# A change to a kernel

A Trainium2 kernel in raw Bass. Each change is traced through the code before it is run; then its result is given, and at the end why.

## The inputs

From the reference program:

~~~python
D_MODEL = 1024
BATCH = 1
SEQ = 256
DEPTH = 1
N_HEADS = 8
HEAD_DIM = 64
ATTN_WIDTH = N_HEADS * HEAD_DIM
KV_RANK = 128
IDX_HEADS = 8
IDX_DIM = 64
TOPK_MAX = 256
Q_BLOCK = 128
CHUNK = 128
GMLP_GROUPS = 4
GMLP_GROUP_DIM = 128
GMLP_WIDTH = GMLP_GROUPS * GMLP_GROUP_DIM
NUM_BUCKETS = 32
MAX_DISTANCE = 128
N_GROUPS = 4
EXPERTS_PER_GROUP = 8
N_EXPERTS = N_GROUPS * EXPERTS_PER_GROUP
TOP_K_INNER = 2
D_FF_EXPERT = 256
EPS = 1e-6
IN_SIZES = (ATTN_WIDTH, KV_RANK, IDX_HEADS * IDX_DIM, IDX_DIM, IDX_HEADS, GMLP_WIDTH, GMLP_WIDTH, D_MODEL, D_MODEL)
IN_COLS = ATTN_WIDTH + KV_RANK + IDX_HEADS * IDX_DIM + IDX_DIM + IDX_HEADS + 2 * GMLP_WIDTH + 2 * D_MODEL
DEPTH_2 = 2
D_RG = D_MODEL
RG_HEADS = 8
RG_HEAD_DIM = D_RG // RG_HEADS
D_ML = D_MODEL
ML_HEADS = 4
ML_HEAD_DIM = D_ML // ML_HEADS
D_MIX = D_RG + D_ML
D_IN = 2 * D_RG + 3 * D_ML
CONV_WIDTH = 4
RG_C = 8.0
ML_CHUNK = 128
_drawn_inputs = setup_inputs
def setup_inputs(seed=0):
    out = dict(first_inputs(seed))
    for name, value in second_inputs(seed + 1).items():
        if name != "x":
            out[name + "_2"] = value
    return out
def setup_inputs(seed=0):
    import zlib
    import numpy as np
    out = dict(_drawn_inputs(seed))
    spreads = {}
    factors = {'kv_norm_g': 4.859,
     'ln_v_g': 8.0,
     'ln_v_b': 8.0,
     'b_spatial': 8.0,
     'norm2_g': 3.461,
     'router_group_b': 3.947,
     'router_expert_b': 3.647,
     'final_norm_g': 5.505,
     'norm_g_2': 8.0,
     'rg_conv_b_2': 6.334,
     'rg_w_a_2': 3.06,
     'rg_b_a_2': 8.0,
     'rg_b_x_2': 8.0,
     'ml_conv_b_2': 8.0,
     'ml_w_if_2': 8.0,
     'ml_norm_g_2': 8.0,
     'final_g_2': 2.854}
    for name, (base, spread) in spreads.items():
        noise = np.random.default_rng([zlib.crc32(name.encode()), seed]).standard_normal(out[name].shape)
        drawn = base * np.exp(spread * noise) if base else spread * noise
        out[name] = __import__('jax').numpy.asarray(drawn.astype(out[name].dtype))
    for name, factor in factors.items():
        out[name] = (out[name] * factor).astype(out[name].dtype)
    return out
~~~

## The kernel

This version passes the check below. Parts that the changes do not touch are left out, as marked.

~~~python
from contextlib import ExitStack
import numpy as np
import concourse.bass as bass
from concourse import mybir
F32 = mybir.dt.float32
ALU = mybir.AluOpType
ACT = mybir.ActivationFunctionType
AX = mybir.AxisListType
P = 128
T = 256
TT = T // P
D = 1024
KB = D // P
HEADS, HD = 8, 64
RANK = 128
TOPK = min(256, T // 4)
BUCKETS = 32
GROUPS, GDIM = 4, 128
EG, EPG = 4, 8
EXPERTS = EG * EPG
FF = 256
EPS = 1e-6
LAYERS = 2
MLH, MLD = 4, 256
TAPS = 4
PAD = TAPS - 1
XW = T + 4
VW = MLD + 1
CW = 256
RING = 6
SLOTS = 64
PAIRS = EXPERTS // 2
BIG = 1e30
MASKED, TAKEN = -1e38, -3e38
SCALE = HD ** -0.5
IDX_SCALE = (8 ** -0.5) * (64 ** -0.5)
C_Q, C_CKV, C_QI, C_KI, C_WI, C_U, C_V, C_GA, C_GB = 0, 512, 640, 1152, 1216, 1224, 1736, 2248, 3272
V_NORM, V_ADA, V_RCW, V_MCW, V_RCB, V_BA, V_BX, V_LAM = 0, 8, 32, 64, 96, 104, 112, 120
OUT_ORDER = ((0, 0), (0, 1), (1, 0), (1, 1), (0, 2), (1, 2), (0, 3), (1, 3))
MIX_BANKS = (7, 4, 0, 1)
ADA_CHUNKS = LAYERS * 3 * D // CW
ADA_LAG = 2
ADA_POOL = 17
LOG1P = [1.0 / k for k in (17, 15, 13, 11, 9, 7, 5, 3)]
class Banks:
    def __init__(self, banks, done, free):
        self.banks, self.done, self.free = banks, done, free
        self.put, self.got, self.names = 0, 0, {}
    def acquire(self, pe, name=None):
        n = self.put
        self.put += 1
        self.names[name] = n + 1
        if n >= len(self.banks):
            pe.wait_ge(self.free, n + 1 - len(self.banks))
        return self.banks[n % len(self.banks)]
    def take(self, eng):
        n = self.got
        self.got += 1
        eng.wait_ge(self.done, n + 1)
        return self.banks[n % len(self.banks)]
    def upto(self, name):
        return self.names[name]
    def bank(self, n):
        return self.banks[(n - 1) % len(self.banks)]
class Chain:
    def __init__(self, eng, sem):
        self.eng, self.sem, self.count = eng, sem, {}
    def skip(self, sem, n):
        self.count[sem.name] = self.count.get(sem.name, 0) + n
    def __call__(self, ins, sem=None):
        sem = sem or self.sem
        n = self.count.get(sem.name, 0) + 1
        self.count[sem.name] = n
        ins.then_inc(sem, 1)
        self.eng.wait_ge(sem, n)
def build(nc, a, out):
    with ExitStack() as ctx:
        def sb(name, shape):
            return ctx.enter_context(nc.sbuf_tensor(name, shape, F32))
        def sem(name):
            return ctx.enter_context(nc.semaphore(name))
        psum = [ctx.enter_context(nc.psum_tensor(f"bank{i}", [P, 512], F32)) for i in range(8)]
# ... lines 83 to 88 left out
        s0, s1, s2, s3, s4 = (sb(f"s{i}", [P, MLH * 2 * VW]) for i in range(5))
        z0, z1, s5, s6, s7 = (sb(n, [P, 2048]) for n in ("z0", "z1", "s5", "s6", "s7"))
        vaug_t = sb("vaug", [P, TT * MLH * VW])
        w4 = sb("w4", [P, 1024])
# ... lines 93 to 101 left out
        colA = sb("colA", [P, 32])
        rowsL = sb("rowsL", [P, LAYERS, P])
        rowsM = sb("rowsM", [16, LAYERS, P])
        colL = sb("colL", [P, LAYERS, P])
        colM = sb("colM", [P, LAYERS, 16])
        small = sb("small", [P, 64])
        rt_b = sb("rt_b", [1, EG + EXPERTS])
        wif = sb("wif", [P, LAYERS, 24, 8])
        bif = sb("bif", [MLH, LAYERS, 2])
        csil = sb("csil", [P, KB])
        adac = sb("adac", [P, LAYERS, 3 * KB])
        allone = sb("allone", [P, P])
        gs = sb("gs", [P, KB])
        n4 = sb("n4", [P, 2, KB])
        lam = sb("lam", [P, 5, LAYERS, KB])
        hb = sb("hb", [P, LAYERS, 2 * KB])
        rsc = sb("rsc", [MLH, 4])
        cols = sb("cols", [P, 4, MLH])
        logit = sb("logit", [P, TT, EG + EXPERTS])
        comb = sb("comb", [P, TT, EXPERTS])
        rt = sb("rt", [P, 128])
        desc = sb("desc", [P, EPG])
        m8 = sb("m8", [P, 8])
        most = ctx.enter_context(nc.sbuf_tensor("most", [P, 1], mybir.dt.int32))
        lneg, labs, lsp, ly, lt = (lam[:, i, :, :] for i in range(5))
        squares = s7[:, :].rearrange("p (t d) -> p t d", t=TT)
        xn = tmp[:, :].rearrange("p (t d) -> p t d", t=TT)
        qT = s0[:, 0:1024].rearrange("p (b t) -> p b t", b=4)
        qiT = s0[:, 1024:2048].rearrange("p (b t) -> p b t", b=4)
        kvT = s1[:, 0:1024].rearrange("p (b t) -> p b t", b=4)
        vnat = s1[:, 1024:2048].rearrange("p (s c) -> p s c", s=TT)
        biasT = s2[:, 0:2048].rearrange("p (h j) -> p h j", h=HEADS)
        idx = s3[:, 0:512].rearrange("p (t s) -> p t s", t=TT)
        maskb = s3[:, 512:1024].rearrange("p (t s) -> p t s", t=TT)
        relu = s3[:, 1024:1536].rearrange("p (b s) -> p b s", b=2)
        sc = s3[:, 1536:2048].rearrange("p (t s) -> p t s", t=TT)
        prob = [[tmp[:, 384 * i:384 * i + P], tmp[:, 384 * i + P:384 * i + 3 * P]] for i in range(2)]
        pT = s4[:, 0:768].rearrange("p (b s q) -> p b s q", b=2, s=3)
        kiT = s4[:, 768:1024]
        cT = s4[:, 1024:1280]
        ckv = s4[:, 1280:1536].rearrange("p (t r) -> p t r", t=TT)
# ... lines 143 to 147 left out
        gv = s5[:, 1024:2048].rearrange("p (t c) -> p t c", t=TT)
        gmT = s6[:, 0:1024].rearrange("p (b t) -> p b t", b=GROUPS)
        oaT = s6[:, 1024:2048].rearrange("p (b t) -> p b t", b=4)
        mgT = s7[:, :].rearrange("p (b t) -> p b t", b=KB)
        mtmp = vaug_t[:, 0:512].rearrange("p (b t) -> p b t", b=2)
        reltab = vaug_t[0:BUCKETS, 512:1024]
# ... lines 154 to 165 left out
        thg = s5[:, 1024:2048].rearrange("p (e n) -> p e n", e=2)
        sg = s6[:, 0:512]
        xg = xn
        hgT = z0[:, 0:KB * P].rearrange("p (b s) -> p b s", b=KB)
# ... lines 170 to 172 left out
        ye = z1[:, 0:D]
        combT = s7[:, 0:512].rearrange("p (q t) -> p q t", q=2)
        pick = mxp[:, 512:1024].rearrange("p (q t s) -> p q t s", q=2, t=TT)
        pickw = mxp[:, 1024:1536].rearrange("p (q t s) -> p q t s", q=2, t=TT)
        slotno = mxp[:, 1536:1536 + SLOTS]
        upto = rxp[:, 512:512 + P]
# ... lines 179 to 185 left out
        def v8(s):
            return s[:, 0:2048].rearrange("p (b t) -> p b t", b=KB)
        rxc, thr, thi, aa, tl = v8(s0), v8(s1), v8(s2), v8(s3), v8(s4)
        zr, zm = v8(z0), v8(z1)
        mc, mqT, mkT = v8(s5), v8(s6), v8(s7)
        mth = v8(tmp)
        mvT = v8(s3)
# ... lines 193 to 206 left out
        relscr = nc.dram_tensor("rel_scratch", (HEADS, 512), F32)
        relscr_ap = relscr.ap() if hasattr(relscr, "ap") else relscr
        diag = bass.AP(relscr_ap.tensor, 0, [[1, P], [512, HEADS], [1, T]])
        def bcast(ap, n):
            return bass.AP(ap.tensor, ap.offset, [[0, P], [1, n]])
        def r8(ap):
            return ap.rearrange("(k p) -> k p", p=P)
        A = Banks(psum[0:4], sem("a_done"), sem("a_free"))
        B = Banks(psum[4:8], sem("b_done"), sem("b_free"))
        slot_full = [sem(f"slot_full{i}") for i in range(RING)]
        chunk_used = sem("chunk_used")
        s_act, s_dve, s_pool = sem("act_step"), sem("dve_step"), sem("pool_step")
        S = {n: sem(n) for n in (
            "x_loaded", "rows_loaded", "small_loaded", "attn_loaded", "rel_loaded", "const_ready", "rowsL_loaded",
            "ssq_ready", "root_wanted", "root_ready", "xn_ready", "relrow_stored", "bias_loaded",
            "relu_used", "idx_masked", "sel_ready", "mask_ready", "sc_ready", "p_ready",
            "prob_ready", "ws_masked", "vln_ready", "mg_ready", "cbc_ready", "csil_ready", "gate_b_loaded",
            "exp_wanted", "exp_ready", "tanh_gate", "silu_ready", "he_ready", "gu_done",
            "gate_done", "down_done", "down_out", "gfin_loaded", "x_stored", "mod_ready", "conv_ready", "rg_gate", "rg_root_wanted",
            "rg_root", "mconv_ready", "mtanh_ready", "mc_ready", "pads_ready", "lf_wanted", "lf_ready",
            "row_wanted", "row_ready", "kw_ready", "hh_ready", "hq_ready",
            "layer_done", "sp_wanted", "sp_ready", "csil_tanh", "ln_loaded",
            "norm2_loaded", "routed", "most_ready", "slots_ready", "gather_done", "gather_ready", "combT_done",
            "combT_ready", "ye_ready", "mixed", "heT_done", "heT_ready", "down_half",
            "rg_done", "ckv_ready", "xg_ready", "ada_summed", "ada_summed_v", "zm_ready", "ident_ready", "ws_loaded")}
        def cols_of(w, c, n=CW):
            return w[:, c:c + n].rearrange("(k p) c -> p k c", p=P)
        w_in = a["w_in"][0]
        chunks = []
        def add(*parts):
            chunks.append(parts)
        full = lambda t: t[:, :].rearrange("p (k c) -> p k c", k=KB)
        def colpart(lo, n):
            return lambda t: full(t)[:, :, lo:lo + n]
        add((colpart(0, 128), cols_of(w_in, C_CKV, 128)), (colpart(128, 64), cols_of(w_in, C_KI, 64)),
            (colpart(192, 64), cols_of(w_in, C_KI, 64)))
        ada_chunks = []
        ada_left = [(l, j) for l in range(LAYERS) for j in range(3 * D // CW)]
        def add_ada(n=1):
            for _ in range(n):
                l, j = ada_left.pop(0)
                ada_chunks.append(len(chunks))
                add((full, cols_of(a["w_ada_2"][l], j * CW)))
# ... lines 250 to 261 left out
        for j in range(4):
            add((full, cols_of(a["w_out"][0], j * CW)))
            if j < 3:
                add_ada(2 if j == 2 else 1)
        assert not ada_left
        first_expert_chunk = len(chunks)
        NB1 = first_expert_chunk
        tail = []
        def addt(*parts):
            tail.append(parts)
        for l in range(LAYERS):
            wi2 = a["w_in_2"][l]
            for j in range(4):
# ... lines 275 to 298 left out
        def ada_done(n):
            return (S["ada_summed"], n + 1) if n < ADA_POOL else (S["ada_summed_v"], n + 1 - ADA_POOL)
        chunk_free = []
        @block.tensor
        def _(pe):
            state = {"n": 0, "free": 0, "ada": 0}
            def chunk(k=None):
                n = state["n"]
                state["n"] += 1
                pe.wait_ge(slot_full[n % RING], fill_value[n])
                return ring[n % RING]
            def tr(dst, src, k=P):
                return pe.transpose(dst, src, ident[0:k, 0:k])
            def transpose_x(ready, tag):
                pe.wait_ge(S["xn_ready"], ready)
                for kb in range(KB):
                    b = B.acquire(pe, f"hT{tag}{kb}")
                    for tt in range(TT):
                        m = tr(b[:, tt * P:(tt + 1) * P], xn[:, tt, kb * P:(kb + 1) * P])
                    m.then_inc(B.done, 1)
            def projT(w, m, rhs, pool, name=None, nk=KB, k0=0, tag=None):
                b = pool.acquire(pe, name)
                for kb in range(nk):
                    if tag:
                        pe.wait_ge(B.free, B.upto(f"hT{tag}{kb}"))
                    mm = pe.matmul(b[:, 0:T], w[:, (k0 + kb) * CW + m * P:(k0 + kb) * CW + (m + 1) * P], rhs[:, kb, :],
                                   start=(kb == 0), stop=(kb == nk - 1))
                mm.then_inc(pool.done, 1)
                return mm
            def used(pool=A, mm=None):
                if mm is None:
                    chunk_free.append((pool.done, pool.put))
                else:
                    state["free"] += 1
                    mm.then_inc(chunk_used, 1)
                    chunk_free.append((chunk_used, state["free"]))
            def ada_job():
                n = state["ada"]
                state["ada"] += 1
                if n < ADA_CHUNKS:
                    state["n"] += 1
                    chunk_free.append(ada_done(n))
                if n >= ADA_LAG:
                    n -= ADA_LAG
                    pe.wait_ge(*ada_done(n))
                    b = A.acquire(pe, f"ada{n}")
                    for m in range(2):
                        mm = pe.matmul(b[:, m:m + 1], adasum[:, n % 3, m * P:(m + 1) * P], allone[:, 0:1],
                                       start=True, stop=True)
                    mm.then_inc(A.done, 1)
# ... lines 349 to 432 left out
            def gate_job():
                if not gate_jobs:
                    return
                j, m = gate_jobs.pop(0)
                if m == 0:
                    gst["w"] = chunk()
                projT(gst["w"], m, hT, A, f"g{2 * j + m}")
                if m == 1:
                    used()
                    ada_job()
# ... lines 443 to 473 left out
            pe.wait_ge(S["vln_ready"], 1)
            pe.wait_ge(S["ln_loaded"], 48)
            pe.wait_ge(A.free, A.upto("wsT"))
            for g in range(GROUPS):
# ... lines 478 to 506 left out
            NR = EG + EXPERTS
# ... lines 508 to 530 left out
            def of_pair(p, k):
                n0 = E0 + k
                return n0 % RING, p * 16 + fill_value[n0]
            def loaded(w):
                pe.wait_ge(slot_full[w[0]], w[1])
                return ring[w[0]]
# ... lines 537 to 552 left out
            def gate_up_own(p):
                pe.wait_ge(S["gather_ready"], p * 2 + 2)
                for c, done in ((0, S["gate_done"]), (1, S["gu_done"])):
                    wt = [full(loaded(of_pair(p, 2 * c + par))) for par in range(2)]
                    for kb in range(KB):
                        for par in range(2):
                            half = slice(par * SLOTS, (par + 1) * SLOTS)
                            mm = pe.matmul(psum[3][half, c * FF:(c + 1) * FF], hgT[:, kb, half], wt[par][:, kb, :],
                                           start=(kb == 0), stop=(kb == KB - 1))
                            if kb == KB - 1:
                                mm.then_inc(done, 1)
# ... lines 564 to 576 left out
            def turn(p):
                pe.wait_ge(S["he_ready"], p + 1)
                for k in range(2):
                    mm = tr(psum[3][:, k * P:(k + 1) * P], he[:, k * P:(k + 1) * P])
                mm.then_inc(S["heT_done"], 1)
            def mix(p, q):
                pe.wait_ge(S["ye_ready"], p * 2 + 2)
                pe.wait_ge(S["combT_ready"], p + 1)
                for r in range(4):
                    if not isinstance(p, int) or p >= 1:
                        pe.wait_ge(S["down_out"], p * 8 + (2 * r - 6))
                    pe.matmul(psum[MIX_BANKS[r]][:, :], combT[:, q, (r // 2) * P:(r // 2 + 1) * P],
                              ye[:, (r % 2) * 512:(r % 2 + 1) * 512], start=True, stop=True) \
                        .then_inc(S["mixed"], 1)
            def pair(p, q):
                gate_up_own(p)
                if not isinstance(p, int) or p >= 1:
                    mix(p - 1, 1 - q)
                turn(p)
                if not isinstance(p, int) or p + 1 < PAIRS:
                    gather(p + 1, 1 - q)
                down_own(p)
# ... lines 599 to 641 left out
            for l in range(LAYERS):
# ... lines 643 to 666 left out
                def out_gate(j):
                    w = full(chunk())
                    for tt in range(TT):
                        b = A.acquire(pe, f"mo{l}{j}{tt}")
                        for kb in range(KB):
                            mm = pe.matmul(b[:, 0:CW], hT[:, kb, tt * P:(tt + 1) * P], w[:, kb, :],
                                           start=(kb == 0), stop=(kb == KB - 1))
                        mm.then_inc(A.done, 1)
                    used()
# ... lines 676 to 679 left out
                def headT(w, src, name):
                    for h in range(MLH):
                        b = A.acquire(pe, f"{name}{l}{h}")
                        for m in range(2):
                            for k in range(2):
                                mm = pe.matmul(b[:, m * T:(m + 1) * T], w[:, 2 * h + k, m * P:(m + 1) * P],
                                               src(2 * h + k), start=(k == 0), stop=(k == 1))
                        mm.then_inc(A.done, 1)
# ... lines 688 to 717 left out
                pe.wait_ge(A.free, A.upto(f"mv{l}3"))
                pe.wait_ge(S["gate_b_loaded"], 16 * 3 * LAYERS)
                b = B.acquire(pe, f"gr{l}")
                for k in range(0, 24, 2):
# ... lines 722 to 732 left out
                def z_job():
                    m = z_left.pop(0)
                    if m % 2 == 0:
                        zst["w"] = chunk()
                    projT(zst["w"], m % 2, hT, A, f"mz{l}{m}")
                    if m % 2:
                        used()
# ... lines 740 to 780 left out
                for n, (kh, j) in enumerate(OUT_ORDER):
# ... lines 782 to 789 left out
                    w = full(chunk())
                    yT = ymT if kh else thr
                    for tt in range(TT):
                        if kh == 0:
# ... lines 794 to 799 left out
                    if kh == 0:
                        used(mm=mm)
                    else:
                        chunk_free.append((A.done, A.upto(f"xo{l}{j}1")))
            assert state["n"] == len(nparts), state
        @block.sync
        def _(sp):
            sp.dma_start(x[:, 0, :], a["x"][0, 0:P, :]).then_inc(S["x_loaded"], 16)
            sp.dma_start(x[:, 1, :], a["x"][0, P:T, :]).then_inc(S["x_loaded"], 16)
            def load_layer_rows():
                for l in range(LAYERS):
                    for row, src in ((V_NORM, r8(a["norm_g_2"][l])), (V_ADA, r8(a["b_ada_2"][l])),
                                     (V_RCW, a["rg_conv_w_2"][l].rearrange("j (k p) -> (j k) p", p=P)),
                                     (V_MCW, a["ml_conv_w_2"][l].rearrange("j (k p) -> (j k) p", p=P)),
                                     (V_RCB, r8(a["rg_conv_b_2"][l])), (V_BA, r8(a["rg_b_a_2"][l])),
                                     (V_BX, r8(a["rg_b_x_2"][l])), (V_LAM, r8(a["rg_lambda_2"][l]))):
                        sp.dma_start(rowsL[row:row + src.shape[0], l, :], src).then_inc(S["rowsL_loaded"], 16)
                    sp.dma_start(rowsM[0:8, l, :], r8(a["ml_conv_b_2"][l])).then_inc(S["rowsL_loaded"], 16)
                    sp.dma_start(rowsM[8:16, l, :], r8(a["ml_norm_g_2"][l])).then_inc(S["rowsL_loaded"], 16)
            def load(n, parts):
                if n >= RING:
                    sp.wait_ge(*chunk_free[n - RING])
                for dst, src in parts:
                    sp.dma_start(dst(ring[n % RING]), src).then_inc(slot_full[n % RING], 16)
            for n, parts in enumerate(chunks):
                load(n, parts)
                if n == 1:
                    load_layer_rows()
            def expert_part(e, kind):
                k = 2 if kind == "w_down" else KB
                return (lambda t: t[:, :].rearrange("p (k c) -> p k c", k=k),
                        a[kind][0, e].rearrange("(k p) c -> p k c", p=P))
            kinds = (("w_gate", S["gate_done"], 1), ("w_up", S["gu_done"], 1), ("w_down", S["down_done"], 4))
            for k, (kind, _, _) in enumerate(kinds):
                for par in range(2):
                    load(E0 + 2 * k + par, [expert_part(par, kind)])
            with sp.Fori(1, PAIRS) as i:
                for k, (kind, used_sem, per_expert) in enumerate(kinds):
                    for par in range(2):
                        n0 = E0 + 2 * k + par
                        sp.wait_ge(used_sem, i * (2 * per_expert) + (par - 1) * per_expert)
                        dst, src = expert_part(i * 2 + par, kind)
                        sp.dma_start(dst(ring[n0 % RING]), src).then_inc(slot_full[n0 % RING], 16)
            for n, parts in enumerate(tail):
                load(L0 + n, parts)
            for tt in range(TT):
                sp.wait_ge(S["layer_done"], LAYERS + tt + 1)
                sp.dma_start(out[0, tt * P:(tt + 1) * P, :], xn[:, tt, :]).then_inc(S["x_stored"], 16)
            sp.wait_ge(S["x_stored"], 32)
        @block.scalar
        def _(act):
            step = Chain(act, s_act)
            f = act.activation
            def roots(n, view):
                act.wait_ge(S["root_wanted"], n)
                step(f(view, view, ACT.Sqrt), S["root_ready"])
            def sumsq():
                for tt in range(TT):
                    step(f(squares[:, tt, :], x[:, tt, :], ACT.Square, accum_out=small[:, tt:tt + 1]), S["ssq_ready"])
            def load_root_table():
                act.wait_ge(S["const_ready"], 1)
                step(f(small[:, 40:41], desc[:, 0:1], ACT.Sqrt))
            def out_copy(dst, n, func=ACT.Copy, **k):
                b = A.take(act)
                step(f(dst, b[:, 0:n], func, **k), A.free)
            ada = {"n": 0}
            def ada_job():
                n = ada["n"] - ADA_LAG
                ada["n"] += 1
                if n >= 0:
                    l, j = divmod(n, 3 * D // CW)
                    out_copy(adac[:, l, 2 * j:2 * j + 2], 2)
            for dst, src in ((rowsA[0:8, :], r8(a["norm1_g"][0])), (rowsA[8:16, :], r8(a["norm2_g"][0])),
                             (rowsA[16:17, :], a["kv_norm_g"]), (rowsA[17:25, :], r8(a["c_2"][0]))):
# ... lines 874 to 876 left out
            act.wait_ge(S["x_loaded"], 32)
            sumsq()
            roots(1, small[:, 2:4])
            act.wait_ge(B.free, B.upto("colA"))
            step(f(csil[:, :], colA[:, 17:25], ACT.Tanh, scale=0.5), S["csil_tanh"])
            for tt in range(TT):
                b = A.take(act)
# ... lines 884 to 888 left out
            roots(2, small[:, 6:8])
            act.wait_ge(S["sp_wanted"], 1)
            step(f(labs, labs, ACT.Exp, scale=-1.0), S["sp_ready"])
            for dst in (qT, qiT):
                for m in range(4):
# ... lines 894 to 919 left out
            def gate_job():
                if gates:
                    t, m = gates.pop(0)
                    out_copy(t[:, m, :], T, ACT.Tanh, scale=0.5)
                    if m % 2:
                        ada_job()
# ... lines 926 to 932 left out
                        if k >= 4:
                            act.wait_ge(A.done, A.upto(f"pT{h - 2}"))
                        step(f(prob[h % 2][tt][:, 0:ns], sc[:, tt, 0:ns], ACT.Exp, bias=rt[:, tt:tt + 1],
                               accum_out=rt[:, 2 + tt:3 + tt]), S["p_ready"])
                gate_job()
                if h >= 1:
                    g = h - 1
                    o = (g % 2) * 64
                    b = A.take(act)
                    step(f(pT[:, g % 2, :, :], b[:, 0:384].rearrange("p (s q) -> p s q", s=3), ACT.Copy), A.free)
                    b = A.take(act)
                    step(f(oaT[o:o + 64, g // 2, :], b[o:o + 64, 0:T], ACT.Copy), A.free)
            for _ in range(8):
                ada_job()
            load_root_table()
            act.wait_ge(B.free, B.upto("xo31"))
            sumsq()
            roots(4, small[:, 2:4])
            act.wait_ge(S["exp_wanted"], 1)
            step(f(rt[:, 8:8 + TT * EG], rt[:, 8:8 + TT * EG], ACT.Exp), S["exp_ready"])
            act.wait_ge(S["exp_wanted"], 2)
            step(f(rt[:, 32:32 + TT * EPG], rt[:, 32:32 + TT * EPG], ACT.Exp), S["exp_ready"])
            for _ in range(ADA_LAG):
                ada_job()
            act.wait_ge(S["most_ready"], 1)
            fullest = act.value_load(most[0:1, 0:1], min_val=0, max_val=T)
            def gathered(p, q):
                for hf in range(2):
                    act.wait_ge(S["gather_done"], p * 2 + (hf + 1))
                    f(hgT[:, 4 * hf:4 * hf + 4, :], psum[hf][:, :].rearrange("p (b s) -> p b s", b=4), ACT.Copy) \
                        .then_inc(S["gather_ready"], 1)
                act.wait_ge(S["combT_done"], p + 1)
                f(combT[:, q, :], psum[2][:, 0:T], ACT.Copy).then_inc(S["combT_ready"], 1)
            def pair(p, q):
# ... lines 967 to 972 left out
                for hf in range(2):
                    if hf == 0:
                        act.wait_ge(S["down_half"], p + 1)
                    else:
                        act.wait_ge(S["down_done"], p * 8 + 8)
                    f(ye[:, hf * 512:(hf + 1) * 512], psum[5 + hf][:, :], ACT.Copy).then_inc(S["ye_ready"], 1)
            def gate_tanh(e, par):
                act.wait_ge(S["gu_done"], e + 1)
                if isinstance(e, int) and e < 2:
                    pass
                else:
                    act.wait_ge(S["he_ready"], e - 1)
                f(thg[:, par, :], psum[par][:, :], ACT.Tanh, scale=0.5).then_inc(S["tanh_gate"], 1)
# ... lines 986 to 997 left out
                with act.Fori(1, EXPERTS // 2) as i:
                    for j in range(2):
                        gate_tanh(i * 2 + j, j)
            load_root_table()
            act.wait_ge(S["down_out"], 4 * EXPERTS)
            sumsq()
            roots(5, small[:, 2:4])
            act.wait_ge(S["xg_ready"], 2)
            for tt in range(TT):
                step(f(squares[:, tt, :], xn[:, tt, :], ACT.Square, accum_out=small[:, 8 + tt:9 + tt]), S["ssq_ready"])
            roots(6, small[:, 10:12])
            for l in range(LAYERS):
                if l == 0:
                    act.wait_ge(S["xg_ready"], 2)
                else:
                    act.wait_ge(S["layer_done"], l)
                    sumsq()
                    roots(6 + 2 * l, small[:, 2:4])
                for hf in range(2):
                    out_copy(gateB[:, hf * 512:(hf + 1) * 512], 512)
                for m in range(KB):
                    out_copy(rxv[:, m, PAD:PAD + T], T)
                for h in range(KB):
                    b = A.take(act)
                    if h == 0:
                        act.wait_ge(S["mod_ready"], l + 1)
                    step(f(thr[:, h, :], b[:, 0:T], ACT.Tanh, scale=0.5, bias=hb[:, l, h:h + 1]))
                    step(f(thi[:, h, :], b[:, T:2 * T], ACT.Tanh, scale=0.5, bias=hb[:, l, KB + h:KB + h + 1]), A.free)
                for h in range(KB):
                    step(f(aa[:, h, :], thr[:, h, :], ACT.Exp, scale=n4[:, 1, h:h + 1], bias=n4[:, 1, h:h + 1]))
                    step(f(tl[:, h, :], thr[:, h, :], ACT.Tanh, scale=n4[:, 0, h:h + 1], bias=n4[:, 0, h:h + 1]),
                         S["rg_gate"])
                def silu_part(dst, th_dst, name):
                    for m in range(KB):
                        b = A.take(act)
                        step(f(dst[:, m, :], b[:, 0:T], ACT.Copy))
                        step(f(th_dst[:, m, :], b[:, 0:T], ACT.Tanh, scale=0.5), A.free)
# ... lines 1035 to 1044 left out
                def out_gate(j):
                    for tt in range(TT):
                        out_copy(oth[:, tt, j * CW:(j + 1) * CW], CW, ACT.Tanh, scale=0.5)
# ... lines 1048 to 1076 left out
                def z_job():
                    m = z_left.pop(0)
                    b = A.take(act)
                    step(f(zm[:, m, :], b[:, 0:T], ACT.Copy))
                    if m >= 2:
                        act.wait_ge(S["zm_ready"], l * KB + m - 1)
                    step(f(zth[m % 2], b[:, 0:T], ACT.Tanh, scale=0.5), A.free)
# ... lines 1084 to 1104 left out
                        if z_left:
                            z_job()
                    if c == 0:
                        for h in range(MLH):
                            for k in range(2):
                                out_copy(caug[:, h, k, :], VW)
                act.wait_ge(S["zm_ready"], (l + 1) * KB)
                step.skip(A.free, 8)
                A.got += 8
                for c in range(TT):
                    for h in range(MLH):
                        act.wait_ge(S["hh_ready"], l * 8 + c * MLH + h + 1)
                        step(f(mth[:, 0, :], hh[:, c, h * MLD:(h + 1) * MLD], ACT.Square,
                               accum_out=small[:, 16 + c * MLH + h:17 + c * MLH + h]), S["ssq_ready"])
                roots(7 + 2 * l, small[:, 24:32])
            act.wait_ge(S["layer_done"], LAYERS)
            sumsq()
            roots(6 + 2 * LAYERS, small[:, 2:4])
        @block.vector
        def _(v):
            step = Chain(v, s_dve)
            tsc, stt, tten = v.tensor_scalar, v.scalar_tensor_tensor, v.tensor_tensor
            roots_n = {"n": 0, "ssq": 0}
            def rstd(dst, src, scale):
                roots_n["n"] += 1
                step(tsc(dst, src, scale, EPS, ALU.mult, ALU.add), S["root_wanted"])
                v.wait_ge(S["root_ready"], roots_n["n"])
                step(v.reciprocal(dst, dst))
            def norm_x():
                roots_n["ssq"] += 2
                v.wait_ge(S["ssq_ready"], roots_n["ssq"])
                rstd(small[:, 2:4], small[:, 0:2], 1.0 / D)
            def take_hT(scale, shift=None):
                for kb in range(KB):
                    b = B.take(v)
                    if shift is None:
                        step(tsc(hT[:, kb, :], b[:, 0:T], scale[:, kb:kb + 1], None, ALU.mult), B.free)
                    else:
                        step(tsc(hT[:, kb, :], b[:, 0:T], scale[:, kb:kb + 1], shift[:, kb:kb + 1], ALU.mult, ALU.add),
                             B.free)
            def log1p(dst, e, y, t):
                step(tsc(t, e, 2.0, None, ALU.add))
                step(v.reciprocal(t, t))
                step(tten(y, e, t, ALU.mult))
                step(tten(t, y, y, ALU.mult))
                step(tsc(dst, t, LOG1P[0], None, ALU.mult))
                for c in LOG1P[1:]:
                    step(stt(dst, dst, c, t, ALU.add, ALU.mult))
                step(stt(dst, dst, 1.0, y, ALU.add, ALU.mult))
                step(tsc(dst, dst, 2.0, None, ALU.mult))
            norm_x()
            for tt in range(TT):
                ins = tsc(xn[:, tt, :], x[:, tt, :], small[:, 2 + tt:3 + tt], None, ALU.mult)
                step(ins, S["xn_ready"]) if tt == 1 else step(ins)
            b = B.take(v)
            step(v.tensor_copy(colA[:, 0:25], b[:, 0:25]), B.free)
            take_hT(colA[:, 0:8])
            v.wait_ge(S["csil_tanh"], 1)
            step(stt(csil[:, :], csil[:, :], 1.0, colA[:, 17:25], ALU.add, ALU.mult))
            step(tsc(csil[:, :], csil[:, :], 0.5, None, ALU.mult), S["csil_ready"])
            v.wait_ge(A.free, A.upto("ckv1"))
            rstd(small[:, 6:8], small[:, 4:6], 1.0 / RANK)
            for tt in range(TT):
                ins = tsc(ckv[:, tt, :], ckv[:, tt, :], small[:, 6 + tt:7 + tt], None, ALU.mult)
                step(ins, S["ckv_ready"]) if tt == 1 else step(ins)
            for l in range(LAYERS):
                b = B.take(v)
                step(v.tensor_copy(colL[:, l, :], b[:, 0:P]))
                step(v.tensor_copy(colM[:, l, :], b[:, P:P + 16]), B.free)
            step(tsc(lneg, colL[:, :, V_LAM:V_LAM + KB], -1.0, None, ALU.mult))
            step(tten(labs, lneg, colL[:, :, V_LAM:V_LAM + KB], ALU.max))
            step(tsc(hb[:, :, :], colL[:, :, V_BA:V_BA + 2 * KB], 0.5, None, ALU.mult), S["sp_wanted"])
            b = B.take(v)
            step(v.tensor_copy(relrow, b[0:HEADS, :]), B.free)
            v.wait_ge(A.free, A.upto("wi"))
            for tt in range(TT):
                ns = (tt + 1) * P
                for h in range(HEADS):
# ... lines 1183 to 1185 left out
                    if h == 0:
                        step(tsc(idx[:, tt, 0:ns], r, wi[:, tt, h:h + 1], None, ALU.mult), S["relu_used"])
                    else:
                        step(stt(idx[:, tt, 0:ns], r, wi[:, tt, h:h + 1], idx[:, tt, 0:ns], ALU.mult, ALU.add),
                             S["relu_used"])
            b = B.take(v)
            step(tsc(cT, b[:, 0:T], colA[:, 16:17], None, ALU.mult), B.free)
            for tt in range(TT):
# ... lines 1194 to 1199 left out
                step(tsc(maskb[:, tt, 0:ns], maskb[:, tt, 0:ns], -1.0, BIG, ALU.add, ALU.mult), S["sel_ready"])
            v.wait_ge(S["sp_ready"], 1)
            log1p(lsp, labs, ly, lt)
            step(stt(lsp, lneg, 0.0, lsp, ALU.max, ALU.add))
# ... lines 1204 to 1208 left out
            rstd(small[:, 12:14], small[:, 12:14], 1.0)
            v.wait_ge(S["ln_loaded"], 48)
            for tt in range(TT):
                step(tsc(gv[:, tt, :], gv[:, tt, :], vst[:, 8 + 2 * tt:9 + 2 * tt], small[:, 12 + tt:13 + tt],
                         ALU.subtract, ALU.mult))
                step(tten(gv[:, tt, :], gv[:, tt, :], lng, ALU.mult))
                ins = tten(gv[:, tt, :], gv[:, tt, :], lnb, ALU.add)
                step(ins, S["vln_ready"]) if tt == 1 else step(ins)
            v.wait_ge(S["mask_ready"], 2)
            for h in range(HEADS):
# ... lines 1219 to 1236 left out
            def ada_sums(count):
                for n in range(ada["n"], ada["n"] + count):
                    c = ada_chunks[n]
                    v.wait_ge(slot_full[c % RING], fill_value[c])
                    v.wait_ge(A.done, A.upto(f"ada{n - 3}"))
                    w, dst = full(ring[c % RING]), adasum[:, n % 3, :]
                    step(tsc(dst, w[:, 0, :], csil[:, 0:1], None, ALU.mult))
                    for kb in range(1, KB):
                        ins = stt(dst, w[:, kb, :], csil[:, kb:kb + 1], dst, ALU.mult, ALU.add)
                        step(ins, S["ada_summed_v"]) if kb == KB - 1 else step(ins)
                ada["n"] += count
# ... lines 1248 to 1271 left out
            NR = EG + EXPERTS
            step(v.tensor_copy(logit[:, :, :], b[:, 0:TT * NR].rearrange("p (t n) -> p t n", t=TT)), B.free)
            v.wait_ge(S["const_ready"], 1)
            def each(t, n):
                return t.unsqueeze(2).broadcast_to([P, TT, n])
            def rt3(c, n):
                return rt[:, c:c + TT * n].rearrange("p (t n) -> p t n", t=TT)
# ... lines 1279 to 1282 left out
            def first_max(onehot, vals, n, t1):
                descs = desc[:, 0:n].unsqueeze(1).broadcast_to([P, TT, n])
                step(v.tensor_reduce(t1, vals, AX.X, ALU.max))
                step(tten(onehot, vals, each(t1, n), ALU.is_equal))
                step(tten(onehot, onehot, descs, ALU.mult))
                step(v.tensor_reduce(t1, onehot, AX.X, ALU.max))
                step(tten(onehot, descs, each(t1, n), ALU.is_equal))
# ... lines 1290 to 1321 left out
            def slots(p, q):
                if not isinstance(p, int) or p >= 2:
                    v.wait_ge(S["combT_done"], p - 1)
                for tt in range(TT):
                    for j in range(2):
                        e = p * 2 + j
                        es = slice(e, e + 1) if isinstance(e, int) else bass.ds(e, 1)
                        js = slice(j * SLOTS, (j + 1) * SLOTS)
                        tsc(pick[:, q, tt, js], slotno, key[:, tt, es], None, ALU.is_equal) \
                            .then_inc(S["slots_ready"], 1)
                        tsc(pickw[:, q, tt, js], slotno, key[:, tt, es], comb[:, tt, es], ALU.is_equal, ALU.mult) \
                            .then_inc(S["slots_ready"], 1)
# ... lines 1334 to 1336 left out
            def act_own(p):
                v.wait_ge(S["tanh_gate"], p + 1)
                stt(sg[:, 0:FF], thgs, 1.0, psum[3][:, 0:FF], ALU.add, ALU.mult).then_inc(S["silu_ready"], 1)
                v.wait_ge(S["silu_ready"], p + 1)
                tten(he, psum[3][:, FF:2 * FF], sg[:, 0:FF], ALU.mult).then_inc(S["he_ready"], 1)
                v.wait_ge(S["he_ready"], p + 1)
            def mix_add(p):
                for r in range(4):
                    v.wait_ge(S["mixed"], p * 4 + (r + 1))
                    if r == 0 and not (isinstance(p, int) and p == 0):
                        v.wait_ge(S["down_out"], p * 8)
                    xs = x[:, r // 2, (r % 2) * 512:(r % 2 + 1) * 512]
                    tten(xs, psum[MIX_BANKS[r]][:, :], xs, ALU.add).then_inc(S["down_out"], 2)
            def pair(p, q):
                act_own(p)
                if not isinstance(p, int) or p >= 1:
                    mix_add(p - 1)
                if not isinstance(p, int) or p + 2 < PAIRS:
                    slots(p + 2, q)
            def gu(e, par):
                v.wait_ge(S["tanh_gate"], e + 1)
                v.scalar_tensor_tensor(sg[:, :], thg[:, par, :], 1.0, psum[par][:, :], ALU.add, ALU.mult) \
                    .then_inc(S["silu_ready"], 1)
                v.wait_ge(S["silu_ready"], e + 1)
                v.tensor_tensor(heT[:, par, :, :], psum[2 + par][:, :].rearrange("p (b t) -> p b t", b=2),
                                sg[:, :].rearrange("p (b t) -> p b t", b=2), ALU.mult).then_inc(S["he_ready"], 1)
                v.wait_ge(S["he_ready"], e + 1)
            def down_add(e):
                for tt in range(TT):
                    for hf in range(2):
                        k = 2 * tt + hf
                        v.wait_ge(S["down_done"], e * 4 + (k + 1))
                        if k == 0 and not (isinstance(e, int) and e == 0):
                            v.wait_ge(S["down_out"], e * 4)
                        xs = x[:, tt, hf * 512:(hf + 1) * 512]
                        v.scalar_tensor_tensor(xs, psum[4 + k][:, :], comb[:, tt, bass.ds(e, 1)] if not isinstance(e, int)
                                               else comb[:, tt, e:e + 1], xs, ALU.mult, ALU.add) \
                            .then_inc(S["down_out"], 1)
# ... lines 1375 to 1384 left out
                def pair_all(p):
                    for par in range(2):
                        gu(p * 2 + par, par)
                    for par in range(2):
                        down_add(p * 2 + par)
# ... lines 1390 to 1393 left out
            def modulation(l):
                mod = adac[:, l, :]
                if l == 0:
                    v.wait_ge(A.free, A.upto(f"ada{ADA_CHUNKS - 1}"))
                step(tten(mod, mod, colL[:, l, V_ADA:V_ADA + 3 * KB], ALU.add))
                step(tten(gdiag, ident[:, :].unsqueeze(1).broadcast_to([P, KB, P]),
                          mod[:, 2 * KB:3 * KB].unsqueeze(2).broadcast_to([P, KB, P]), ALU.mult), S["cbc_ready"])
                step(stt(gs[:, :], mod[:, KB:2 * KB], 1.0, colL[:, l, V_NORM:V_NORM + KB], ALU.add, ALU.mult))
                step(tsc(n4[:, 0, :], lsp[:, l, :], 4.0, None, ALU.mult))
                step(tsc(n4[:, 1, :], lsp[:, l, :], -4.0, None, ALU.mult), S["mod_ready"])
# ... lines 1404 to 1418 left out
            for l in range(LAYERS):
# ... lines 1420 to 1427 left out
                def conv(dst, src, wcol, bcol, m, signal):
                    step(tsc(dst[:, m, :], src[:, m, 0:T], wcol(0, m), bcol(m), ALU.mult, ALU.add))
                    for j in range(1, TAPS):
                        ins = stt(dst[:, m, :], src[:, m, j:j + T], wcol(j, m), dst[:, m, :], ALU.mult, ALU.add)
                        step(ins, signal) if j == TAPS - 1 else step(ins)
                if l == 0:
                    v.wait_ge(S["pads_ready"], 1)
# ... lines 1435 to 1455 left out
                step(stt(thr[:, :, :], thr[:, :, :], 0.5, zr[:, :, :], ALU.mult, ALU.mult), S["rg_done"])
                v.wait_ge(S["gate_b_loaded"], 16 * 3 * LAYERS)
                b = B.take(v)
                for r in range(4):
                    step(v.tensor_copy(rows[:, r, :], b[32 * r:32 * r + MLH, 0:T]), B.free if r == 3 else None)
                for r in range(2):
                    step(stt(rows[:, r, :], rows[:, r, :], bif[:, l, r:r + 1], rows[:, 2 + r, :], ALU.add, ALU.add))
# ... lines 1463 to 1471 left out
                for c in range(TT):
                    cs = slice(c * P, (c + 1) * P)
                    step(v.tensor_tensor_scan(rows[:, 4, cs], rows[:, 3, cs], rows[:, 3, cs],
                                              0.0 if c == 0 else rsc[:, 1:2], ALU.max, ALU.max))
                    if c == 0:
                        step(tten(rsc[:, 1:2], rows[:, 4, P - 1:P], rows[:, 7, P - 1:P], ALU.add))
# ... lines 1478 to 1483 left out
                def z_job():
                    m = z_left.pop(0)
                    v.wait_ge(A.free, A.upto(f"mz{l}{m}"))
                    step(stt(zm[:, m, :], zth[m % 2], 1.0, zm[:, m, :], ALU.add, ALU.mult), S["zm_ready"])
# ... lines 1488 to 1493 left out
                for c in range(TT):
                    for h in range(MLH):
# ... lines 1496 to 1500 left out
                        if c == 0:
                            step(v.tensor_copy(hn[:, :], b[:, 0:VW]), B.free)
                        else:
                            v.wait_ge(A.free, A.upto(f"in{l}{h}"))
                            step(tten(hn[:, :], b[:, 0:VW], inter[:, h % 2, :], ALU.add), B.free)
# ... lines 1506 to 1517 left out
                for c in range(TT):
                    for h in range(MLH):
                        hv = hh[:, c, h * MLD:(h + 1) * MLD]
                        n = 24 + c * MLH + h
                        ins = tsc(hv, hv, small[:, n:n + 1], None, ALU.mult)
                        step(ins, S["hq_ready"]) if (c, h) == (1, MLH - 1) else step(ins)
                for m in range(KB):
                    b = B.take(v)
                    step(stt(ymT[:, m, :], b[:, 0:T], colM[:, l, 8 + m:9 + m], zm[:, m, :], ALU.mult, ALU.mult), B.free)
                for j in range(4):
                    for tt in range(TT):
                        n = A.upto(f"xo{l}{j}{tt}")
                        v.wait_ge(A.done, n)
                        cs = slice(j * CW, (j + 1) * CW)
                        tten(gated[:, tt, :], A.bank(n)[:, 0:CW], gateB[:, cs], ALU.mult).then_inc(A.free, 1)
                        v.wait_ge(A.free, n)
                        ins = tten(x[:, tt, cs], x[:, tt, cs], gated[:, tt, :], ALU.add)
                        step(ins, S["layer_done"]) if (j, tt) == (3, 1) else step(ins)
            norm_x()
            v.wait_ge(S["gfin_loaded"], 32)
            for tt in range(TT):
                step(stt(xn[:, tt, :], x[:, tt, :], small[:, 2 + tt:3 + tt], gfin[:, :], ALU.mult, ALU.mult),
                     S["layer_done"])
        @block.gpsimd
        def _(g):
            step = Chain(g, s_pool)
            step(g.memset(ident[:, :], 0.0))
            step(g.affine_select(out=ident[:, :], in_=ident[:, :], compare_op=ALU.not_equal, fill=1.0, base=0,
                                 pattern=[[-1, P]], channel_multiplier=1), S["ident_ready"])
            g.dma_start(norm2, bcast(a["norm2_g"][0], D)).then_inc(S["norm2_loaded"], 16)
            s = S["small_loaded"]
            NR = EG + EXPERTS
            g.dma_start(wi_w[:, :, :], cols_of(w_in, C_WI, 8)).then_inc(s, 16)
# ... lines 1551 to 1556 left out
            g.dma_start(wsn, a["w_spatial"][0].rearrange("g i j -> i g j")).then_inc(S["ws_loaded"], 16)
            g.dma_start(lng, bcast(a["ln_v_g"][0], 512)).then_inc(S["ln_loaded"], 16)
            g.dma_start(lnb, bcast(a["ln_v_b"][0], 512)).then_inc(S["ln_loaded"], 16)
            g.dma_start(bsp[0:1, :], a["b_spatial"].rearrange("a g i -> a (g i)")).then_inc(S["ln_loaded"], 16)
            step(g.memset(anti[:, :], 0.0))
            step(g.affine_select(out=anti[:, :], in_=anti[:, :], compare_op=ALU.not_equal, fill=1.0 / SCALE,
# ... lines 1563 to 1575 left out
            for k in range(EPG):
                step(g.memset(desc[:, k:k + 1], float(EPG - k)), S["const_ready"] if k == EPG - 1 else None)
            g.wait_ge(B.free, B.upto("relrow"))
            g.dma_start(relscr_ap, relrow).then_inc(S["relrow_stored"], 16)
# ... lines 1580 to 1585 left out
            def ada_sums(count):
                for n in range(ada["n"], ada["n"] + count):
                    c = ada_chunks[n]
                    g.wait_ge(slot_full[c % RING], fill_value[c])
                    if n >= 3:
                        g.wait_ge(A.done, A.upto(f"ada{n - 3}"))
                    w = full(ring[c % RING])
                    step(g.tensor_tensor(w, w, csil[:, :].unsqueeze(2).broadcast_to([P, KB, CW]), ALU.mult))
                    step(g.tensor_tensor(w[:, 0:4, :], w[:, 0:4, :], w[:, 4:8, :], ALU.add))
                    step(g.tensor_tensor(w[:, 0:2, :], w[:, 0:2, :], w[:, 2:4, :], ALU.add))
                    step(g.tensor_tensor(adasum[:, n % 3, :], w[:, 0, :], w[:, 1, :], ALU.add), S["ada_summed"])
                ada["n"] += count
# ... lines 1598 to 1610 left out
            ada_sums(2)
            for l in range(LAYERS):
                g.dma_start(wif[:, l, :, :], a["ml_w_if_2"][l].rearrange("(k p) g -> p k g", p=P)) \
                    .then_inc(S["gate_b_loaded"], 16)
# ... lines 1615 to 1623 left out
            step(g.memset(vaug[:, :, :, MLD:VW], 1.0), S["pads_ready"])
            g.wait_ge(S["layer_done"], LAYERS)
            g.dma_start(gfin[:, :], bcast(a["final_g_2"], D)).then_inc(S["gfin_loaded"], 16)
def bucket_of_distance():
    n = np.maximum(T - 1 - np.arange(512), 0)
    exact = BUCKETS // 2
    nf = np.maximum(n, 1).astype(np.float32)
    large = exact + (np.log(nf / np.float32(exact)) / np.float32(np.log(128 / exact))
                     * np.float32(BUCKETS - exact)).astype(np.int32)
    bucket = np.where(n < exact, n, np.minimum(large, BUCKETS - 1))
    return (np.arange(BUCKETS)[:, None] == bucket[None, :]).astype(np.float32)
def kernel(**inputs):
# ... lines 1636 to 1639 left out
    for name, value in list(inputs.items()) + [("bucket_of_distance", bucket_of_distance())]:
        value = np.ascontiguousarray(value)
        arrays[f"in_{name}"] = value
        args[name] = nc.dram_tensor(f"in_{name}", value.shape, mybir.dt.from_np(value.dtype), kind="ExternalInput").ap()
    out = nc.dram_tensor("out", (1, T, D), F32, kind="ExternalOutput").ap()
# ... lines 1645 to 1648 left out
~~~

## The check

Each version is built for the chip and then run in the instruction-level simulator with its race detector on. The run must end, and the outputs must be finite and agree with the reference within bounds. A version can fail by a data race, a semaphore race, a deadlock, NaN or inf, wrong values, a read of memory that it has not written, or a refusal by the build. The simulator fills memory that was never written with NaN and refuses most reads of bytes that still belong to an earlier tile.

## Change 1, to the kernel above

~~~diff
--- before.py
+++ after.py
@@ -225,7 +225,7 @@
             "gate_done", "down_done", "down_out", "gfin_loaded", "x_stored", "mod_ready", "conv_ready", "rg_gate", "rg_root_wanted",
             "rg_root", "mconv_ready", "mtanh_ready", "mc_ready", "pads_ready", "lf_wanted", "lf_ready",
             "row_wanted", "row_ready", "kw_ready", "hh_ready", "hq_ready",
-            "layer_done", "sp_wanted", "sp_ready", "csil_tanh", "ln_loaded",
+            "layer_done", "tile0_done", "sp_wanted", "sp_ready", "csil_tanh", "ln_loaded",
             "norm2_loaded", "routed", "most_ready", "slots_ready", "gather_done", "gather_ready", "combT_done",
             "combT_ready", "ye_ready", "mixed", "heT_done", "heT_ready", "down_half",
             "rg_done", "ckv_ready", "xg_ready", "ada_summed", "ada_summed_v", "zm_ready", "ident_ready", "ws_loaded")}
@@ -853,8 +853,10 @@
             def roots(n, view):
                 act.wait_ge(S["root_wanted"], n)
                 step(f(view, view, ACT.Sqrt), S["root_ready"])
-            def sumsq():
+            def sumsq(ready=((), ())):
                 for tt in range(TT):
+                    if ready[tt]:
+                        act.wait_ge(*ready[tt])
                     step(f(squares[:, tt, :], x[:, tt, :], ACT.Square, accum_out=small[:, tt:tt + 1]), S["ssq_ready"])
             def load_root_table():
                 act.wait_ge(S["const_ready"], 1)
@@ -945,8 +947,7 @@
             for _ in range(8):
                 ada_job()
             load_root_table()
-            act.wait_ge(B.free, B.upto("xo31"))
-            sumsq()
+            sumsq([(B.free, B.upto(f"xo3{tt}")) for tt in range(TT)])
             roots(4, small[:, 2:4])
             act.wait_ge(S["exp_wanted"], 1)
             step(f(rt[:, 8:8 + TT * EG], rt[:, 8:8 + TT * EG], ACT.Exp), S["exp_ready"])
@@ -1010,8 +1011,7 @@
                 if l == 0:
                     act.wait_ge(S["xg_ready"], 2)
                 else:
-                    act.wait_ge(S["layer_done"], l)
-                    sumsq()
+                    sumsq([(S["tile0_done"], l), (S["layer_done"], l)])
                     roots(6 + 2 * l, small[:, 2:4])
                 for hf in range(2):
                     out_copy(gateB[:, hf * 512:(hf + 1) * 512], 512)
@@ -1117,8 +1117,7 @@
                         step(f(mth[:, 0, :], hh[:, c, h * MLD:(h + 1) * MLD], ACT.Square,
                                accum_out=small[:, 16 + c * MLH + h:17 + c * MLH + h]), S["ssq_ready"])
                 roots(7 + 2 * l, small[:, 24:32])
-            act.wait_ge(S["layer_done"], LAYERS)
-            sumsq()
+            sumsq([(S["tile0_done"], LAYERS), (S["layer_done"], LAYERS)])
             roots(6 + 2 * LAYERS, small[:, 2:4])
         @block.vector
         def _(v):
@@ -1532,7 +1531,7 @@
                         tten(gated[:, tt, :], A.bank(n)[:, 0:CW], gateB[:, cs], ALU.mult).then_inc(A.free, 1)
                         v.wait_ge(A.free, n)
                         ins = tten(x[:, tt, cs], x[:, tt, cs], gated[:, tt, :], ALU.add)
-                        step(ins, S["layer_done"]) if (j, tt) == (3, 1) else step(ins)
+                        step(ins, (S["tile0_done"], S["layer_done"])[tt] if j == 3 else None)
             norm_x()
             v.wait_ge(S["gfin_loaded"], 32)
             for tt in range(TT):
~~~

### Trace

**Step 1. The hunks, in order.**
- Hunk 1 adds the semaphore `tile0_done` to `S`.
- Hunk 2 gives `sumsq` a per-tile list of waits. It still writes `squares[:, tt, :]` and `small[:, tt:tt+1]` and reads `x[:, tt, :]`.
- Hunk 3, before `roots(4, ...)`: the single wait `B.free >= upto("xo31")` becomes `upto("xo30")` before tile 0 and `upto("xo31")` before tile 1.
- Hunk 4, top of recurrent layer `l >= 1`: `tile0_done >= l` before tile 0, `layer_done >= l` before tile 1.
- Hunk 5, end of the last layer: the same pair with value `LAYERS`.
- Hunk 6, vector: the add for `(j, tt) = (3, 0)` now increments `tile0_done` and not `s_dve`; `(3, 1)` still increments `layer_done`.

**Step 2. The semaphore and the Chain counts.** `tile0_done` is in `S`, so every lookup resolves. For `j < 3` the conditional expression gives `None`, and `Chain` then uses `s_dve`. For `j == 3` the tuple index gives `tile0_done` at tt=0 and `layer_done` at tt=1. In layer 0 the chain increments `tile0_done` to 1 and vector waits for 1; in layer 1 it reaches 2. `s_dve` gets one increment fewer per layer, but its waits use the running count in `Chain`, so they shift with it. No printed line waits on `s_dve` from another engine. One more semaphore against the 256 on the core, of which some are reserved, is small growth.

**Step 3. Who else counts on `layer_done`?** It reaches 1 after layer 0 and 2 after layer 1, then 3 and 4 from the final `xn` writes. Sync waits for `LAYERS + tt + 1`, which is 3 and 4. gpsimd waits for 2. All are as before.

**Step 4. Default arguments of `sumsq`.** `ready=((), ())` is falsy for both tiles, so the calls after `x_loaded` and after `down_out` add no wait. The `down_out` and `x_loaded` waits stand in front of them unchanged. The lists passed elsewhere hold non-empty tuples, and `act.wait_ge(*ready[tt])` unpacks a semaphore and a value.

**Step 5. Are the `x` reads covered at the recurrent layers?** The last writes to `x[:, 0, :]` in layer 0 are the adds at (0,0), (1,0), (2,0) and (3,0), each of 256 columns. Each `step` waits for its completion, and the last one signals `tile0_done = 1`. Vector's next add at (3,1) touches `x[:, 1, 768:1024]`. ACT reading `x[:, 0, :]` after `tile0_done >= 1` overlaps no vector write to `x`. Tile 1 waits for `layer_done`. The `x` side closes.

**Step 6. `small[:, 0:2]`.** Square of tile 0 writes column 0 earlier. The vector work still running at (3,1) uses `gated`, `gateB`, `x` and a PSUM bank, not `small`. `norm_x` waits for both `ssq_ready` increments before it reads. The column is safe.

**Step 7. What does the early Square write besides `small`?** Its main output goes to `squares`, and `squares = s7[:, :].rearrange("p (t d) -> p t d", t=TT)`. Tile 0 is s7 columns 0 to 1023 and tile 1 is columns 1024 to 2047. The question is which readers of `s7` the old wait held back. In the first block, `mgT = s7[:, :].rearrange("p (b t) -> p b t", b=KB)`, so block b is s7 columns 256b to 256b+255. Tile 0 of `squares` is therefore blocks 0 to 3 of `mgT` with all 256 tokens, not the first 128 tokens of all eight blocks. The two views split the buffer along different axes.

**Step 8. PE's reads of `mgT`, hunk 3.** The chunks for `w_out` are four, each of CW = 256 columns with KB = 8 contraction blocks, and the names `xo3{tt}` give one bank per token tile. The issuing lines lie in the part left out (478 to 506). The printed shapes point to one form: bank `xo3{tt}` is the product of the merged gate output for tokens tt·128 to tt·128+127, all eight contraction blocks, with a `w_out` chunk. `mgT` is the only printed 8-block view named for that merge (`mg_ready`), and `w_out` needs 8 blocks of contraction. On that reading:
- xo30 reads s7 columns 256b+0 to 256b+127 for b = 0 to 7;
- xo31 reads s7 columns 256b+128 to 256b+255 for b = 0 to 7.

For b = 0 to 3 the latter are columns 128–255, 384–511, 640–767 and 896–1023. All of them lie in `squares[:, 0, :]`.

**Step 9. Is Square of tile 0 ordered after the xo31 matmuls?** ACT now waits only for `B.free >= upto("xo30")`. That increment comes after the evacuation of bank xo30, which needed PE's completion of xo30. Pool B has four banks, so PE issues xo31 without waiting for xo30 to be freed. The free of xo30 says nothing about xo31's matmuls, which come later in PE order. The old wait on xo31 covered them, because its evacuation follows B.done of xo31.

**Step 10. Could another ACT wait supply the order?** Before `sumsq` stand eight `ada_job()` calls and `load_root_table()`. The root table needs only `const_ready`. An `ada_job` waits on A.done of an ada matmul, which would order PE's xo31 reads only if PE issued it after xo31. The chunk list puts ada chunks after w_out j = 0, 1 and 2 and none after j = 3. ACT runs its last ADA_LAG = 2 jobs only after the exps of the router, behind `sumsq`. The eight earlier jobs therefore belong to chunks at or before j = 2, ahead of xo3. None of them reaches xo31. `step` orders ACT only with itself. The pair, ACT's write of s7 0–1023 and PE's read of the same bytes for xo31, stays unordered.

**Step 11. Hunks 4 and 5, the same output buffer.** In a recurrent layer s7 is `mkT`. The last projection, xo{l}31, reads `ymT`, whose definition is left out, so its home is not visible. If it lies in s7, the same overlap arises: 4 blocks of 256 tokens against tile 0, with `tile0_done` signalled after xo{l}30 is consumed. This is left open.

**Step 12. Values, if the race is lost.** Vector's evacuation and its signal to ACT compete with 8 matmuls of xo31. PE could well have finished in the simulated timing, so wrong numbers are not certain. A race detector goes by ordering and reports the pair in either case.

**Step 13. Weighing.** Names, Chain counts, `layer_done`, `x` and `small` all hold. The fault is the output `squares` in s7: the tile-0 half of it is blocks 0 to 3 of `mgT`, still read for the second token tile. It is met at hunk 3, ahead of any recurrent layer. No printed line orders the two accesses, though the matmul lines themselves are not visible. The forecast is a data race on s7 between ACT's Square of tile 0 and PE's xo31 matmuls.

Verdict before the run: it fails with a data race (chance of passing: 6 in 100).

### Result

The version failed with a data race.

~~~text
RaceCondition: Single-core race (core 0)
WRITE(s7) without proper synchronization with prior op READ(s7) which is PE instruction #607, but this WRITE is only synchronized with PE instructions through #606.
Prior Instruction I-894 :  PE Matmult wait:S[b_free]>=53 out=[dt.float32@bank4_set:[[512, 128], [1, 256]]] in=[dt.float32@ring0_set:[[2048, 128], [1, 256]], dt.float32@s7_set+128:[[2048, 128], [1, 128]]] start_tensor_calc=True stop_tensor_calc=False tile_size=(128, 128) tile_position=(0, 0) 
Current Instruction I-4243 : ACT Activation wait:S[b_free]>=56 out=[dt.float32@s7_set:[[2048, 128], [1, 1024]], dt.float32@small_set:[[64, 128], [1, 1]]] in=[dt.float32@x_set:[[2048, 128], [1, 1024]], 0, 1, 0] func=ActivationFunctionType.Square  update:S[ssq_ready]++1
~~~

## Trying a fix

Step 9 found it. `I-4243` is tile 0's Square, waiting only for `b_free` 56; `I-894`, acquired behind 53, is xo31 (put number 57), reading s7 from column 128. A `B.done` wait orders it; step 11's possible recurrent overlap needs `A.done`. Both spare vector's last add.

~~~diff
--- before.py
+++ after.py
@@ -948,4 +948,5 @@
                 ada_job()
             load_root_table()
+            act.wait_ge(B.done, B.upto("xo31"))
             sumsq([(B.free, B.upto(f"xo3{tt}")) for tt in range(TT)])
             roots(4, small[:, 2:4])
@@ -1012,4 +1013,5 @@
                     act.wait_ge(S["xg_ready"], 2)
                 else:
+                    act.wait_ge(A.done, A.upto(f"xo{l - 1}31"))
                     sumsq([(S["tile0_done"], l), (S["layer_done"], l)])
                     roots(6 + 2 * l, small[:, 2:4])
@@ -1118,4 +1120,5 @@
                                accum_out=small[:, 16 + c * MLH + h:17 + c * MLH + h]), S["ssq_ready"])
                 roots(7 + 2 * l, small[:, 24:32])
+            act.wait_ge(A.done, A.upto(f"xo{LAYERS - 1}31"))
             sumsq([(S["tile0_done"], LAYERS), (S["layer_done"], LAYERS)])
             roots(6 + 2 * LAYERS, small[:, 2:4])
~~~

The new waits count the last projection's completion, so PE has finished its reads before tile 0's Square writes s7. Tile 0 still need not wait for vector's last add. PE needs nothing that ACT does behind these waits to finish those projections, so no deadlock is expected. The remaining risk is the left-out home of `gated`: if it shares columns 0 to 1023 of s7, vector's tile-1 work would still race with the early Square. Chance of passing: 80 in 100.

The patched version passed the check.

The run confirms that the `B.done` wait closes the reported race; the patched version was not run on a chip. It cures the fault and gives up the overlap of tile 0's Square with the `xo31` matmuls; the overlap with vector's last add stays possible. The `A.done` waits guess at where the left-out `ymT` lies; no run tested them alone, so they may be needless. The definition of `squares` is another place to mend.

## Why change 1 failed

A buffer may be overwritten only after every read of its old contents is ordered before the write, and that holds for an ACTIVATE's unused main output too. The rule comes from the message and the code. Before the change, `act.wait_ge(B.free, B.upto("xo31"))` protected these bytes, because that bank is freed only after its matmuls have completed. The Trainium skill's page "Trainium Architecture — The Big Picture" says engines run in parallel and synchronise only through semaphores, so a chip may overwrite blocks 0 to 3 of `mgT` before the `xo31` matmuls on those blocks have read them and give wrong sums.

The trace in hindsight. Steps 7 to 9 decided it, and they hold. Step 8 rebuilt the matmul operands from shapes because those lines are left out; the message shows only the first `xo31` matmul, which reads columns 128 to 255 of `s7`, as step 8 gives for block 0. The operands of the other blocks remain inferred. Step 10 also rested on unprinted PE job order, and the message's account of what the write is synchronised with confirms it. The patched version keeps all the new waits before the reads of `x`, which bears out step 5 for the simulator. Step 11's doubt about `ymT` in `s7` stays unsettled: the first run stopped earlier, and the patched version orders that pair whether or not it exists. The pass also reports no race from `gated`, the risk that the forecast named. Step 12's view that values might survive was not run.

To carry over. When a wait before an instruction is loosened, check everything the instruction writes, including the discarded main output of an ACTIVATE with an accumulator output: map its buffer columns against every other view of that buffer that an engine may still be reading or writing.
